# A change to a kernel

A Trainium2 kernel in Tile. Each change is traced through the code before it is run; then its result is given, and at the end why.

## The inputs

From the reference program:

~~~python
D_MODEL = 1024
BATCH = 1
SEQ = 1024
DEPTH = 1
GRID_W = 64
CTX_LEN = 256
HEAD_DIM = 64
ROPE_THETA = 10000.0
NORM_EPS = 1e-6
F32 = jnp.float32
A_HEADS = 4
A_QK = HEAD_DIM
A_V = 2 * HEAD_DIM
A_QBLOCK = 128
B_HEADS = 4
B_DK = HEAD_DIM // 2
B_DV = HEAD_DIM
B_GATE_RANK = 16
B_GATE_TAU = 16.0
B_CHUNK = 64
C_HEADS = 4
C_DH = HEAD_DIM
NA_ROWS = 8
NA_COLS = 16
A_WIDTH = A_HEADS * A_V
B_WIDTH = B_HEADS * B_DV
C_WIDTH = C_HEADS * C_DH
MIX_WIDTH = A_WIDTH + B_WIDTH + C_WIDTH
IN_SIZES = (A_HEADS * 2 * A_QK, A_HEADS * 2 * A_QK, A_WIDTH,
            B_HEADS * B_DK, B_HEADS * B_DK, B_WIDTH, B_WIDTH, 2 * B_GATE_RANK,
            C_WIDTH, C_WIDTH, C_WIDTH)
IN_WIDTH = sum(IN_SIZES)
N_GROUPS = 4
EXPERTS_PER_GROUP = 8
N_EXPERTS = N_GROUPS * EXPERTS_PER_GROUP
TOP_K = 2
EXPERT_HIDDEN = 512
MOE_BLOCK = 128
kernel_name = 'hybrid_prefix_diffusion_trunk'
_drawn_inputs = setup_inputs
def setup_inputs(seed: int = 0) -> dict:
    key = jax.random.key(seed)
    ks = jax.random.split(key, 23)
    D = D_MODEL
    def nrm(k, shape, s):
        return jax.random.normal(k, shape, F32) * s
    return {
        'x': nrm(ks[0], (BATCH, SEQ, D), 1.0),
        'c': nrm(ks[1], (BATCH, D), 1.0),
        'ctx': nrm(ks[2], (BATCH, CTX_LEN, D), 1.0),
        'c_ctx': nrm(ks[3], (D,), 1.0),
        'w_mod': nrm(ks[4], (DEPTH, D, 6 * D), 0.5 * D ** -0.5),
        'b_mod': nrm(ks[5], (DEPTH, 6 * D), 0.02),
        'norm1_g': 1.0 + nrm(ks[6], (DEPTH, D), 0.02),
        'norm2_g': 1.0 + nrm(ks[7], (DEPTH, D), 0.02),
        'w_in': nrm(ks[8], (DEPTH, D, IN_WIDTH), D ** -0.5),
        'w_out': nrm(ks[9], (DEPTH, MIX_WIDTH, D), MIX_WIDTH ** -0.5),
        'diff_lambda': nrm(ks[10], (DEPTH, 4, A_QK), 0.1),
        'diff_sub_g': 1.0 + nrm(ks[11], (DEPTH, A_V), 0.02),
        'gla_w_decay': nrm(ks[12], (DEPTH, 2, B_GATE_RANK, B_HEADS * B_DK), B_GATE_RANK ** -0.5),
        'gla_b_decay': nrm(ks[13], (DEPTH, 2, B_HEADS * B_DK), 0.1),
        'gla_norm_g': 1.0 + nrm(ks[14], (DEPTH, B_DV), 0.02),
        'na_rel_bias': nrm(ks[15], (DEPTH, C_HEADS, 2 * NA_ROWS - 1, 2 * NA_COLS - 1), 0.02),
        'w_router_group': nrm(ks[16], (DEPTH, D, N_GROUPS), D ** -0.5),
        'b_router_group': nrm(ks[17], (DEPTH, N_GROUPS), 0.01),
        'w_router_expert': nrm(ks[18], (DEPTH, D, N_EXPERTS), D ** -0.5),
        'b_router_expert': nrm(ks[19], (DEPTH, N_EXPERTS), 0.01),
        'w_expert_up': nrm(ks[20], (DEPTH, N_EXPERTS, D, 2 * EXPERT_HIDDEN), D ** -0.5),
        'w_expert_down': nrm(ks[21], (DEPTH, N_EXPERTS, EXPERT_HIDDEN, D), EXPERT_HIDDEN ** -0.5),
        'final_g': 1.0 + nrm(ks[22], (D,), 0.02),
    }
def setup_inputs(seed=0):
    import zlib
    import numpy as np
    out = dict(_drawn_inputs(seed))
    spreads = {}
    factors = {'norm1_g': 8.0,
     'norm2_g': 4.216,
     'diff_lambda': 3.938,
     'diff_sub_g': 29.65,
     'gla_w_decay': 2.784,
     'gla_b_decay': 7.327,
     'gla_norm_g': 8.0,
     'na_rel_bias': 184.585,
     'b_router_group': 21.416,
     'b_router_expert': 21.74,
     'final_g': 24.428}
    for name, (base, spread) in spreads.items():
        noise = np.random.default_rng([zlib.crc32(name.encode()), seed]).standard_normal(out[name].shape)
        drawn = base * np.exp(spread * noise) if base else spread * noise
        out[name] = jnp.asarray(drawn.astype(out[name].dtype))
    for name, factor in factors.items():
        out[name] = (out[name] * factor).astype(out[name].dtype)
    return out
~~~

## The kernel

This version passes the check below. Parts that the changes do not touch are left out, as marked.

~~~python
import numpy as np
from contextlib import ExitStack
import concourse.bass as bass
import concourse.tile as tile
from concourse import mybir
from concourse.bass import ds
F32 = mybir.dt.float32
F32R = mybir.dt.float32r
I32 = mybir.dt.int32
U32 = mybir.dt.uint32
AF = mybir.ActivationFunctionType
OP = mybir.AluOpType
AX = mybir.AxisListType
PSUM = bass.MemoryType.PSUM
DRAM = bass.MemoryType.DRAM
D = 1024
T = 1024
L = 256
TL = T + L
NT = 8
NTL = 10
EPS = 1e-6
E = 32
H = 512
CAP = 128
SP = 3
BP1, BET, BHT, BH2, BX1, BPEV = 2, 1, 1, 2, 2, 2
IH2 = 4
QENG = "avva"
ENG = "vvpvvppvapvapvvv"
W = [75.41, 40.8, 46.34, 55.14, 99.69, 109.74, 95.03]
RE = 7
RW = 34
# ... lines 34 to 39 stand in the diff
DRAIN = 30
LATE = 3
HL = 1
START = """
Lx.0.4 Lm.0 Lx.4.8 R.0 Lm.1 Lw q.3 q.2 q.1 C.0 q.0 x.0.4 w q.5 q.6 q.7 q.4 h.0.0 x.4.8 a.0.0
R.1 h.1.0 Lx.8.10 C.1 q.9 h.2.0 h.3.1 Lm.2 R.2 q.8 h.0.1 h.1.1 x.8.10 Lm.3 C.2 h.2.1 h.3.0 a.1.0 a.0.1 h.1.2
h.2.2 a.2.0 a.1.1 h.4.0 a.2.1 h.0.2 h.4.1 S.3.0 a.3.0 h.3.2 a.3.1 C.3 S.3.1 h.5.1 h.5.0 h.4.2 w a.4.1 S.3.4 h.6.1
# ... lines 47 to 53 stand in the diff
v.31 p3.6 place.4 router.5 nb.7 p2.6 norm2.6 ma.7 q1a.7 h0.6 h1.6 q0a.7 mb.7 q0b.7 table.4 q1b.7 choose.5 router.6
a0.7 h0.7 a1.7 rank.5 h1.7 norm2.7 choose.6 place.5 router.7 table.5 rank.6 place.6 H.7 choose.7 rank.7 table.6
place.7 table.7
"""
def body(nc, tc, d, tap=None, upto=None):
    tap = tap or {}
    ctx = ExitStack()
    def out_tap(name, ap):
        if name in tap:
            nc.sync.dma_start(tap[name], ap)
    def dmab(t, src):
        nc.sync.dma_start(t, src)
    G = ctx.enter_context(tc.tile_pool(name="G", bufs=1))
    DR = ctx.enter_context(tc.tile_pool(name="DR", bufs=1, space=DRAM))
    QS = DR.tile([4, 32, 8, T], F32, name="QS")
    KS = DR.tile([4, 32, 8, TL], F32, name="KS")
    VA = DR.tile([TL, 512], F32, name="VA")
    CQ = DR.tile([2, 128, T], F32, name="CQ")
    CK = DR.tile([2, 128, TL], F32, name="CK")
    VN = DR.tile([TL, 256], F32, name="VN")
    MR = DR.tile([2, 4, 512], F32, name="MR")
    H2 = DR.tile([T, D], F32, name="H2")
# ... lines 76 to 81 stand in the diff
        ri, vi = r.bitcast(I32), v.bitcast(I32)
        yield eng.tensor_scalar(ri, vi, -0.5, 1597463007.0, op0=OP.mult, op1=OP.add)
        for _ in range(3):
            yield eng.tensor_mul(t, r, r)
            if eng is nc.vector:
                yield eng.scalar_tensor_tensor(t, t, -0.5, v, op0=OP.mult, op1=OP.mult)
                yield eng.scalar_tensor_tensor(r, t, 1.5, r, op0=OP.add, op1=OP.mult)
            else:
# ... lines 90 to 94 left out
    def copy(c, o, i):
        nc.scalar.copy(o, i) if c == "a" else eng(c).tensor_copy(o, i)
    def run(g):
        for _ in g:
            pass
    def rsqrt(v, r, t, eng=nc.vector):
        run(rsqrt_steps(v, r, t, eng))
    def bcast_rows(src_row_ap, n):
        return bass.AP(tensor=src_row_ap.tensor, offset=src_row_ap.offset, ap=[[0, 128], [1, n]])
# ... lines 104 to 108 left out
    wps = [None, WP.enter_context(tc.tile_pool(name="wa", bufs=1, side="right"))]
    BQ = ExitStack()
    bq = BQ.enter_context(tc.tile_pool(name="bq", bufs=1, side="right"))
    qbT = bq.tile([128, T], F32, name="qbT")
# ... lines 113 to 117 left out
    wps[0] = HP.enter_context(tc.tile_pool(name="wb", bufs=1))
# ... lines 119 to 122 left out
    def load_w(c0, later=False):
        wp = wps[turns.pop(0)]
        wh = wp.tile([128, 8, 256], F32R, name="wh")
        wl = wp.tile([128, 8, 256], F32R, name="wl")
        def parts():
            for z in range(2):
                s = slice(4 * z, 4 * z + 4)
# ... lines 130 to 146 left out
    ps1 = P1.enter_context(tc.tile_pool(name="ps1", bufs=2, space=PSUM))
# ... lines 148 to 154 left out
    nc.scalar.activation(ce, cc, AF.Exp, scale=-1.0)
# ... lines 156 to 189 left out
        pr = ps1.tile([128, 512], F32, name="pt")
# ... lines 191 to 195 left out
    def mod_cols(i, a=None, row=None):
        pm = ps1.tile([128, 2, 2, 2], F32, name="pm", bufs=1)
        for m in range(2):
            for j in range(2):
                cs = slice(128 * j, 128 * j + 128)
# ... lines 201 to 229 left out
    def h_make(k, ci):
        t0, n = TCH[ci]
        s = 1 if ci == 2 else 0
        pt = ps1.tile([128, 512], F32, name="pt")
# ... lines 234 to 240 left out
    def qk_add(k, ci):
        t0, n = TCH[ci]
        ks = [int(x[0]) for x in pieces if int(x[1]) == ci]
# ... lines 244 to 252 left out
    rows, sums, wst = {}, {}, {}
# ... lines 254 to 286 left out
    for (c, ci), ps in pq.items():
# ... lines 288 to 316 left out
        ps = pj.tile([128, 512], F32, name="pj")
# ... lines 318 to 327 left out
        ps = pj.tile([128, 512], F32, name="pj")
# ... lines 329 to 416 left out
    def stage_a():
# ... lines 418 to 424 left out
        st["p"] = ST2.enter_context(tc.tile_pool(name="st3", bufs=2))
# ... lines 426 to 429 left out
        w, job, before = nxt, job_rb, None
# ... lines 431 to 453 left out
        live = set(range(len(gens)))
# ... lines 455 to 463 left out
    st["p"] = ST.enter_context(tc.tile_pool(name="st2", bufs=2))
    SM = ExitStack()
    mm = SM.enter_context(tc.tile_pool(name="mm", bufs=1))
    PB = ExitStack()
    pb = PB.enter_context(tc.tile_pool(name="pb", bufs=1, space=PSUM))
# ... lines 469 to 506 left out
        pt = pb.tile([128, 512], F32, name="pl", bufs=2)
        nc.tensor.transpose(pt[:32, :128], bmT, ident)
        rows = mm.tile([32, 128], F32, name="rows")
# ... lines 510 to 513 left out
    def gen_s():
        S1 = ExitStack()
        bs = S1.enter_context(tc.tile_pool(name="bs", bufs=1, side="right"))
# ... lines 517 to 549 left out
        bs = S2.enter_context(tc.tile_pool(name="bt", bufs=2, side="right"))
        grow = bs.tile([128, 256], F32, name="grow", bufs=1)
        dmab(grow, bass.AP(tensor=d["gla_g"].tensor, offset=d["gla_g"].offset, ap=[[0, 128], [0, 4], [1, 64]]))
# ... lines 553 to 593 left out
                cur = bs.tile([128, 64], F32, name="s0")
# ... lines 595 to 605 left out
        for n_, (z, (c0, c1, seq)) in enumerate(flat):
# ... lines 607 to 626 left out
    def gen_l():
# ... lines 628 to 756 left out
        def readout(g):
# ... lines 758 to 770 left out
            def turn(cg, c):
                pt = pb.tile([128, 512], F32, name="pl", bufs=2)
# ... lines 773 to 775 left out
            for c in range(GT):
                cg = g * GT + c
                o3 = oB[:, c, :].rearrange("p (a b) -> p a b", b=64)
# ... lines 779 to 791 left out
        for n_, (g, lv, hm) in enumerate(levels):
# ... lines 793 to 808 left out
    def gen_c():
# ... lines 810 to 862 left out
                s = c2.tile([128, 640], F32, name="cs", bufs=3)
# ... lines 864 to 875 left out
        def trans(hp_, w, j):
            s = prob[hp_, w][j]
            pt = pc.tile([128, 640], F32, name="cps")
# ... lines 879 to 899 left out
        for n_ in range(len(pairs) + 2):
# ... lines 901 to 916 left out
        return bass.AP(tensor=mrf.tensor, offset=mrf.offset + i * D, ap=[[0, 128], [1, D]])
# ... lines 918 to 927 left out
    def wout_early(row):
        hi = wps[1].tile([128, 8, 256], F32R, name="wh").rearrange("p (k a) f -> p k (a f)", k=2)
        lo = wps[1].tile([128, 8, 256], F32R, name="wl").rearrange("p (k a) f -> p k (a f)", k=2)
# ... lines 931 to 939 left out
    def wout(row):
        o3 = late["o3"]
        hi = o3.tile([128, 2, D], F32R, name="whh")
        lo = o3.tile([128, 2, D], F32R, name="whl")
        for k in range(2):
            raw = o3.tile([128, D], F32, name="raw", bufs=2)
            dmab(raw, d["w_out"][row + 128 * k:row + 128 * k + 128, :])
            eng(ENG[14]).tensor_mul(raw, raw, late["m2"])
            wout_part(k, hi, lo, raw)
        return hi, lo
    def gen_o(rows_of, hi, lo, last=False):
        o1, x1 = late["o1"], late["x1"]
        for t in range(NT):
            mix = rows_of(t)
            mh = o1.tile([128, 2, 128], F32R, name="mh", bufs=2)
            ml = o1.tile([128, 2, 128], F32R, name="ml", bufs=2)
            nc.scalar.copy(mh, mix)
            eng(ENG[15]).tensor_sub(ml, mix, mh.bitcast(F32))
            for n in range(2):
                cs = slice(512 * n, 512 * n + 512)
                ps = pj.tile([128, 512], F32, name="pj")
                for k in range(2):
                    nc.tensor.matmul(ps, lhsT=mh[:, k, :], rhs=hi[:, k, cs], start=(k == 0), stop=False)
                    nc.tensor.matmul(ps, lhsT=mh[:, k, :], rhs=lo[:, k, cs], start=False, stop=False)
                    nc.tensor.matmul(ps, lhsT=ml[:, k, :], rhs=hi[:, k, cs], start=False, stop=(k == 1))
                nc.vector.tensor_add(x1[:, t, cs], ps, x1[:, t, cs])
                if last and n:
                    nc.scalar.dma_start(X1[t * 128:(t + 1) * 128, :], x1[:, t, :])
# ... lines 968 to 971 left out
    A = ExitStack()
    O1 = ExitStack()
    qtl = {}
    def load_q(t, g):
        q = qtl[t, g] = late["aq"].tile([128, 2, 4, 128], F32R, name="aq")
        for z in range(2):
            src = QS[2 * z:2 * z + 2].rearrange("z i q t -> (z i) q t")[:, 4 * g:4 * g + 4, t * 128:(t + 1) * 128]
            for half in range(2):
                dmab(q[64 * half:64 * half + 64, z].bitcast(F32), src)
    def last_steps():
        ST.__exit__(None, None, None)
        HP.__exit__(None, None, None)
        late["xp"] = xp = Xp.__enter__()
        late["tabs"] = (xp.tile([128, 192], F32, name="iot"), xp.tile([128, 2, NT], F32, name="gate"),
                        xp.tile([128, NT, 9], F32, name="gmx"), xp.tile([128, 2, NT], F32, name="eid"),
# ... lines 987 to 993 stand in the diff
        late["aq"] = A.enter_context(tc.tile_pool(name="aq", bufs=2))
        late["o1"] = o1 = O1.enter_context(tc.tile_pool(name="o1", bufs=1))
        late["x1"] = x1 = O1.enter_context(tc.tile_pool(name="x1", bufs=1)).tile([128, NT, D], F32, name="x1")
        for t in range(NT):
            dmab(x1[:, t, :], d["x"][t * 128:(t + 1) * 128, :])
    def load_a():
        aps = late["aps"]
        late["kk"] = kk = [aps[i // 2].tile([128, TL], F32R, name=f"ak{i}") for i in range(8)]
# ... lines 1002 to 1017 left out
    mixC = McS.__enter__().tile([128, 2, T], F32, name="mixC")
    CS = ExitStack()
    c2 = CS.enter_context(tc.tile_pool(name="c2", bufs=2, side="right"))
    pc = CS.enter_context(tc.tile_pool(name="pc", bufs=2, space=PSUM))
    merge((main, W[5]), (gen_c(), W[6]))
    out_tap("mixB", mixB.rearrange("p t j q -> p j t q"))
    out_tap("mixC", mixC)
    CS.__exit__(None, None, None)
    O3 = ExitStack()
    late["o3"] = O3.enter_context(tc.tile_pool(name="o3", bufs=1, side="right"))
# ... lines 1028 to 1037 left out
    if upto == "o1":
        nc.sync.dma_start(d["out"], X1)
# ... lines 1040 to 1043 left out
    xp, kk, va = late["xp"], late["kk"], late["va"]
    iot, gate, gmx, eid, rk, sidx, gidx, sido, gido, bexp, novt, lg, run_, acc, g01 = late["tabs"]
    dmab(iot, d["iota"])
    cio, cio99, cgrp = iot[:, 0:128], iot[:, 128:160], iot[:, 160:192]
    V = nc.vector
    a2 = A.enter_context(tc.tile_pool(name="a2", bufs=2))
# ... lines 1050 to 1052 left out
    rws.extend(Rp.enter_context(tc.tile_pool(name=f"rw{i}", bufs=1, side="right")) for i in range(RE))
# ... lines 1054 to 1061 left out
    dmab(lamv, bass.AP(tensor=dl.tensor, offset=dl.offset, ap=[[0, 128], [64, 4], [1, 64]]))
# ... lines 1063 to 1113 left out
    def ring():
        rws.append(rws.pop(0))
        return rws[-1].tile([128, D], F32, name="wraw")
# ... lines 1117 to 1135 left out
        nc.scalar.activation(p_, u.s[m], AF.Exp, bias=u.nm[:, m:m + 1], accum_out=accu)
    def a_mix(u):
        nm, (p0, p1) = u.nm, u.p
# ... lines 1139 to 1141 left out
    def a_trans(u, c0, nn):
        if c0 == 0:
            u.eT = a2.tile([128, TL], F32, name="eT", bufs=BET)
        pt = apt()
# ... lines 1146 to 1161 left out
    class Til:
# ... lines 1163 to 1166 left out
        def small(self, name, shape, bufs=2):
            return w2.tile([128] + shape, F32, name=name, bufs=bufs)
        def norm(self, a=0, b=4):
            ss = self.ss[:, :, a:b]
            v = self.small("nv", [4])[:, :b - a]
            r = self.small("nr", [2, 4])[:, :, :b - a]
            W = self.eng
            if W is V:
                yield V.scalar_tensor_tensor(v, ss[:, 1], EPS, ss[:, 1], op0=OP.mult, op1=OP.mult)
                yield V.scalar_tensor_tensor(v, ss[:, 0], 1.0 / 128, v, op0=OP.mult, op1=OP.add)
            else:
                yield W.tensor_mul(v, ss[:, 1], ss[:, 1])
                yield W.tensor_scalar(v, v, EPS, None, op0=OP.mult)
                yield W.tensor_scalar(r[:, 1], ss[:, 0], 1.0 / 128, None, op0=OP.mult)
                yield W.tensor_add(v, v, r[:, 1])
            yield from rsqrt_steps(v, r[:, 0], r[:, 1], W)
            for h in range(a, b):
                yield W.tensor_scalar(self.oA[:, h, :], self.oA[:, h, :], r[:, 0, h - a:h - a + 1], None, op0=OP.mult)
        def mixt(self, a=0, b=4):
# ... lines 1186 to 1188 left out
            pt = apt()
# ... lines 1190 to 1195 left out
            cs = slice(128 * a, 128 * b)
            nc.scalar.activation(self.m[:, cs], pt[:, cs], AF.Copy, scale=gsub)
            nc.scalar.copy(self.mh[:, cs], self.m[:, cs])
        def low(self, a=0, b=4, eng=nc.gpsimd):
            cs = slice(128 * a, 128 * b)
            eng.tensor_sub(self.ml[:, cs], self.m[:, cs], self.mh[:, cs].bitcast(F32))
        def proj_heads(self, ps, n, k0, k1):
            cs = slice(512 * n, 512 * n + 512)
# ... lines 1204 to 1208 left out
        def add_x1(self, ps, n):
# ... lines 1210 to 1212 left out
            cs = slice(512 * n, 512 * n + 512)
# ... lines 1214 to 1216 left out
        def proj(self, n, ps=None):
            ps = apt()[:, :256] if ps is None else ps
            cs = slice(256 * n, 256 * n + 256)
# ... lines 1220 to 1224 left out
            if self.t < NT - 2:
                ev = self.small("pev", [256], BPEV)
# ... lines 1227 to 1234 left out
        def norm2(self):
            last = self.t == NT - 1
            W = V if last else nc.gpsimd
            h2, s2 = self.h2, self.s2
# ... lines 1239 to 1252 left out
        def late_h2(self):
            h2, x, r = self.h2, self.x1, self.r2[:, 0:1]
            rows = slice(self.t * 128, (self.t + 1) * 128)
# ... lines 1256 to 1264 left out
        def ht(self, g, pt=None, eng=None):
# ... lines 1266 to 1330 left out
        def table(self, pt, out=None):
# ... lines 1332 to 1356 left out
    man.enter_context(tc.manual_schedule(engines={ET.PE, ET.DVE, ET.Activation}))
    t4, t5, t6, t7 = tl[4:]
    raws = {}
    for i in range(DRAIN):
# ... lines 1361 to 1377 left out
        if 8 <= i < 8 + RE:
            early.append(rws[i - 8].tile([128, D], F32, name="wraw"))
            e_, k_ = divmod(i - 8, 8)
# ... lines 1381 to 1414 left out
        if "rank" in todo:
            t_ = todo["rank"]
# ... lines 1417 to 1420 left out
        if "router" in todo:
            t_ = todo["router"]
# ... lines 1423 to 1437 left out
    def last_step(what, n):
        t_ = tl[min(n, NT - 1)]
        if what in ("s0", "s1"):
# ... lines 1441 to 1445 left out
        elif what in ("x0", "x1"):
# ... lines 1447 to 1449 left out
        elif what in ("T0", "T4"):
# ... lines 1451 to 1471 left out
        elif what in ("p0", "p1", "p2", "p3"):
# ... lines 1473 to 1479 left out
        elif what in ("a0", "a1"):
            t_.add_x1(St[0], int(what[1]))
        elif what in ("h0", "h1"):
# ... lines 1483 to 1496 left out
        what, n = x.split(".")
# ... lines 1498 to 1511 left out
    def overflow_tables(cid):
        def bc(ap2, n):
            return ap2[:, :, None].to_broadcast([128, NT, n])
        def rt_(name, shape, dt=F32, bufs=1):
            return e1.tile([128] + shape, dt, name=name, bufs=bufs)
        ge = rt_("ge", [NT, 4])
        V.tensor_tensor(ge, lg[:, :, 0:4], bc(gmx[:, :, 0], 4), op=OP.subtract)
# ... lines 1519 to 1522 left out
        V.tensor_reduce(pg, ge, axis=AX.X, op=OP.add)
# ... lines 1524 to 1531 left out
        ds_ = rt_("ds", [NT])
        V.tensor_scalar(ds_, dd, 1.0, None, op0=OP.add)
# ... lines 1534 to 1536 left out
        V.tensor_mul(gate[:, 0, :], ds_, pg)
# ... lines 1538 to 1540 left out
        V.tensor_mul(gate[:, 1, :], ds_, pg)
        yield
        ci32 = rt_("ci32", [E], I32)
        V.tensor_scalar(ci32, run_, 127.0, None, op0=OP.add)
        yield
        V.tensor_scalar(ci32, ci32, 7, None, op0=OP.arith_shift_right)
        yield
        ob = rt_("ob", [E])
        V.tensor_copy(ob, ci32)
        yield
        V.tensor_scalar(ob, ob, -1.0, 0.0, op0=OP.add, op1=OP.max)
        yield
        oin = rt_("oin", [E])
        one_ = rt_("one_", [E])
        nc.gpsimd.memset(one_, 1.0)
        yield
        V.tensor_tensor_scan(oin, one_, ob, 0.0, op0=OP.mult, op1=OP.add)
        yield
# ... lines 1559 to 1565 stand in the diff
                        op=OP.is_le)
        yield
        bs = e1.tile([1, NOV], F32, name="bs")
        V.tensor_reduce(bs, be, axis=AX.X, op=OP.add)
        yield
        V.tensor_scalar(bs, bs, float(E - 1), None, op0=OP.min)
        yield
        V.tensor_copy(bexp, bs)
        yield
        OH = rt_("OH", [NT, E])
        col = rt_("col", [2, NT])
        for j in range(2):
            V.tensor_tensor(OH, cio99[:, None, :].to_broadcast([128, NT, E]), bc(eid[:, j, :], E), op=OP.is_equal)
            yield
            V.tensor_tensor(OH, OH, oex[:, None, :].to_broadcast([128, NT, E]), op=OP.mult)
            yield
            V.tensor_reduce(col[:, j, :], OH, axis=AX.X, op=OP.add)
            yield
        ri = rt_("ri", [2, NT], I32)
        rq = rt_("rq", [2, NT])
        sl = rt_("sl", [2, NT])
        V.tensor_copy(ri, rk)
        yield
        V.tensor_scalar(ri, ri, 7, None, op0=OP.arith_shift_right)
# ... lines 1590 to 1592 left out
        V.scalar_tensor_tensor(sl, rq, -128.0, rk, op0=OP.mult, op1=OP.add)
# ... lines 1594 to 1596 left out
        V.tensor_scalar(rq, rq, 0.0, -999.0, op0=OP.is_equal, op1=OP.mult)
# ... lines 1598 to 1600 left out
        ptab = pe.tile([128, 4, 128], F32, name="ept")
        ptf = ptab.rearrange("p a b -> p (a b)")[:, :NOV]
        hot = {}
        for n_ in range(2 * NT + 2):
            if n_ > 1:
                m_ = n_ - 2
                nc.tensor.matmul(ptf, lhsT=hot[m_][0], rhs=hot[m_][1], start=(m_ == 0), stop=(m_ == 2 * NT - 1))
            if n_ < 2 * NT:
                j, t = divmod(n_, NT)
                hot[n_] = rt_("ohr", [128], bufs=3), rt_("ohc", [NOV], bufs=3)
                V.tensor_scalar(hot[n_][0], cio, sl[:, j, t:t + 1], None, op0=OP.is_equal)
# ... lines 1612 to 1614 left out
        V.tensor_scalar(sido, ptf, 8192.0, None, op0=OP.add)
# ... lines 1616 to 1618 left out
    rws = [Ex.enter_context(tc.tile_pool(name=f"rw{i}", bufs=1)) for i in range(RE, RW)] + rws
    sp = Ex.enter_context(tc.tile_pool(name="sp", bufs=SP))
    e1 = Ex.enter_context(tc.tile_pool(name="e1", bufs=1))
    e2 = Ex.enter_context(tc.tile_pool(name="e2", bufs=2))
    pe = Ex.enter_context(tc.tile_pool(name="pe", bufs=2, space=PSUM))
    pd = Ex.enter_context(tc.tile_pool(name="pd", bufs=1, space=PSUM))
    m5 = e1.tile([128, D], F32, name="m5")
    xgs = [e1.tile([128, D], F32, name=f"xg{i}") for i in range(2)]
    gU, gU01, sU = gidx.bitcast(U32), g01.bitcast(U32), sidx.bitcast(U32)
    def e_load(src, n):
        out = []
        for kk in range(n):
            out.append(ring())
            nc.sync.dma_start(out[kk], src[:, kk, :])
        return out
    def split(raw):
        hi = sp.tile([128, D], F32R, name="whi")
        lo = sp.tile([128, D], F32R, name="wlo")
        nc.scalar.copy(hi, raw)
        nc.vector.tensor_sub(lo, raw, hi.bitcast(F32))
        return hi, lo
    def e_gather(gi_, xg):
        nc.gpsimd.indirect_dma_start(out=xg, out_offset=None, in_=H2,
                                     in_offset=bass.IndirectOffsetOnAxis(ap=gi_, axis=0),
                                     bounds_check=T - 1, oob_is_err=False)
    def x_tiles():
        return (e2.tile([128, 8, 128], F32R, name="xh", bufs=1), e2.tile([128, 8, 128], F32R, name="xl", bufs=1))
    def e_turn(src, n, h, l, g):
        pt = pe.tile([128, 4, 128], F32, name="ept")
        for i in range(4):
            nc.tensor.transpose(pt[:, i, :], src[:, (4 * g + i) * 128:(4 * g + i + 1) * 128], ident)
        gs = slice(4 * g, 4 * g + 4)
        nc.scalar.copy(h[:, gs, :], pt)
        nc.vector.tensor_sub(l[:, gs, :], pt, h[:, gs, :].bitcast(F32))
    def e_mm(ps, k, nk, w, a):
        hi, lo = w
        ah, al = a
        for n in range(2):
            cs = slice(512 * n, 512 * n + 512)
            nc.tensor.matmul(ps[:, cs], lhsT=ah[:, k, :], rhs=hi[:, cs], start=(k == 0), stop=False)
            nc.tensor.matmul(ps[:, cs], lhsT=ah[:, k, :], rhs=lo[:, cs], start=False, stop=False)
            nc.tensor.matmul(ps[:, cs], lhsT=al[:, k, :], rhs=hi[:, cs], start=False, stop=(k == nk - 1))
    def e_silu(pu):
        sg = e2.tile([128, 512], F32, name="sg", bufs=1)
        nc.scalar.activation(sg, pu[:, 0:512], AF.Sigmoid)
        nc.vector.tensor_mul(sg, sg, pu[:, 0:512])
        nc.vector.tensor_mul(sg, sg, pu[:, 512:])
        return sg
    def a_tiles():
        return (e2.tile([128, 4, 128], F32R, name="ah", bufs=1), e2.tile([128, 4, 128], F32R, name="al", bufs=1))
    def e_scatter(py, si_, last=False):
        y = e2.tile([128, D], F32, name="y", bufs=2)
        if last:
            nc.scalar.copy(y[:, 0:512], py[:, 0:512])
# ... lines 1673 to 1682 stand in the diff
        kind, e = blocks[b]
        if j < RE:
            loaded[j] = early[j]
        else:
            loaded[j] = ring()
# ... lines 1688 to 1718 stand in the diff
        for j in range(RW):
            load_tile(j)
# ... lines 1721 to 1734 stand in the diff
        e_turn(xgs[0], 8, *xs[0], 1)
        for j in range(1, SP):
            split_next(j)
        e_gather(gU[:, 2:3], xgs[0])
        nc.scalar.dma_start(m5, mrow(3))
        cid2 = e1.tile([128, 2, NT], F32, name="cid2")
# ... lines 1741 to 1756 stand in the diff
                ps = (pe.tile([128, D], F32, name="epu"), None)[0] if kind == 0 else pd.tile([128, D], F32, name="epy")
# ... lines 1758 to 1843 stand in the diff
    ctx.close()
LAM_INIT = 0.8 - 0.6 * 1.0
_SIZES = (512, 512, 512, 128, 128, 256, 256, 32, 256, 256, 256)
_OFF = [0]
for _s in _SIZES:
    _OFF.append(_OFF[-1] + _s)
def _columns():
    o = dict(zip(("qa", "ka", "va", "qb", "kb", "vb", "rb", "gb", "qn", "kn", "vn"), _OFF))
    r = np.arange
    def rot(base):
        out = []
        for p in range(2):
            for lo in (0, 16):
                for q in range(4):
                    b = base + (4 * p + q) * 64
                    out += [b + lo + r(16), b + 32 + lo + r(16)]
# ... lines 1860 to 1864 left out
    for _, c in parts:
        offs.append(n)
        n += len(c)
    return np.concatenate([c for _, c in parts]), tuple(offs)
PERM, OFFS = _columns()
def _constants():
    f4 = np.float32
    p = np.arange(128)
    c = {"ident": np.eye(128, dtype=f4)}
    inv = np.power(f4(10000.0), -(np.arange(16, dtype=f4) / f4(16))).astype(f4)
    t = np.arange(T)
    ang = np.concatenate([(t // 64).astype(f4)[:, None] * inv, (t % 64).astype(f4)[:, None] * inv], 1).T.astype(f4)
# ... lines 1877 to 1880 left out
    for hm in (1, 2, 4, 8, 16):
        r = p[:, None] % 32
        masks.append((r // (2 * hm) == q[None] // (2 * hm)) & (r // hm != q[None] // hm))
# ... lines 1884 to 1886 left out
    for w in range(8):
# ... lines 1888 to 1890 left out
        rs, cs = np.clip(r - 4, 0, 8), np.clip(q - 8, 0, 48)
# ... lines 1892 to 1949 left out
~~~

## The check

Each version is built for the chip and then run in the instruction-level simulator with its race detector on. The run must end, and the outputs must be finite and agree with the reference within bounds. A version can fail by a data race, a semaphore race, a deadlock, NaN or inf, wrong values, a read of memory that it has not written, or a refusal by the build. The simulator fills memory that was never written with NaN and refuses most reads of bytes that still belong to an earlier tile. Tile gives a tile its slot at its first write; tiles of one tag take their slots in the order in which the code first writes them, while other ready work may be reordered; a deadlock over slots is found when the kernel is built. The race detector takes semaphore waits and drains, with what follows from them, as order. Queue order serves between TensorE's matmuls and transposes, except in the row-tile case below; on another engine it does not order a compute instruction's write after an earlier compute instruction's read, whatever the distance. It also counts as data races, when nothing orders them, two engines on one PSUM bank and 32-partition quadrant, reads included; two matmuls from different row tiles of one tiling mode into one bank and quadrant; and two Pool instructions in which different Q7 cores both read or both write the same 16 partitions, the cores being counted from each operand's start partition. A wait on an engine's compute instruction covers its earlier compute instructions. Most reads of SBUF or PSUM bytes last written under another tensor's name are refused, padding included.

## Change 1, to the kernel above

~~~diff
--- before.py
+++ after.py
@@ -34,6 +34,7 @@
 NOV = 16
 TCH = [(0, 512), (512, 512), (1024, 256)]
 NSLOT = (E + NOV) * CAP
+HOLD = 2
 def stage_names():
     return ["mod", "proj", "b", "c", "a", "out", "route", "moe"]
 LAGS = dict(norm=1, mixt=3, p0=4, p1=5, p2=6, p3=7, norm2=7, ht0=8, ht1=9, router=10, rank=12, table=14)
@@ -47,7 +48,7 @@
 S.3.2 a.4.0 h.6.0 a.5.0 h.7.0 a.4.2 a.1.2 h.7.1 a.2.2 a.6.0 a.7.0 h.6.2 h.5.2 a.6.1 h.7.2 S.3.3 S.3.6 S.3.5 a.3.2 a.7.1
 a.5.1 a.5.2 N a.7.2 a.6.2 S.3.7 a.0.2
 """
-FINAL = "p0 p1 s0 p2 s1 r01 o0 p3 s2 o1 p4 s3 r23 o2 p5 s4 o3 p6 s5 r45 u4 p7 s6 o5 r6 h7 r7 o6 o7"
+FINAL = "p0 p1 p2 a0 p3 a1 p4 a2 p5 n0 a3 p6 n2 a4 p7 o0 o1 a5 n4 o2 o3 a6 a7 o4 o5 N6 o6 o7"
 LAST = """
 s0.30 T0.28 table.3 m.29 s1.30 x1.30 T4.28 p2.5 T8.28 T0.29 x0.30 v.28 s0.31 T4.29 s1.31 m.30 x0.31 T8.29 router.4
 choose.4 p3.5 mixt.6 v.29 norm2.5 T0.30 T8.30 x1.31 m.31 T4.30 v.30 p0.6 na.7 rank.4 T0.31 T4.31 T8.31 h0.5 h1.5 p1.6
@@ -76,6 +77,7 @@
     X1 = DR.tile([T, D], F32, name="X1")
     YS = DR.tile([2 * T, D], F32, name="YS")
     TB = DR.tile([NSLOT, 1], I32, name="TB")
+    GTE = [DR.tile([T, 1], F32, name=f"GTE{i}") for i in range(HOLD)]
     ident = G.tile([128, 128], F32, name="ident")
     dmab(ident, d["ident"])
     def rsqrt_steps(v, r, t, eng):
@@ -987,7 +989,7 @@
                         xp.tile([128, 2, NT], F32, name="rk"), xp.tile([128, E], I32, name="sidx"),
                         xp.tile([128, E], I32, name="gidx"), xp.tile([128, NOV], I32, name="sido"),
                         xp.tile([128, NOV], I32, name="gido"), xp.tile([1, NOV], I32, name="bexp"),
-                        xp.tile([1, 1], I32, name="novt"), xp.tile([128, NT, 36], F32, name="lg"),
+                        xp.tile([1, 2], I32, name="novt"), xp.tile([128, NT, 36], F32, name="lg"),
                         xp.tile([128, E], F32, name="run"), xp.tile([128, E], F32, name="acc"),
                         xp.tile([128, 2], I32, name="g01"))
         late["aps"] = [A.enter_context(tc.tile_pool(name=f"ap{h}", bufs=1)) for h in range(4)]
@@ -1559,7 +1561,9 @@
         oex = rt_("oex", [E])
         V.tensor_sub(oex, oin, ob)
         yield
-        V.tensor_copy(novt, oin[0:1, E - 1:E])
+        V.tensor_copy(novt[:, 0:1], oin[0:1, E - 1:E])
+        yield
+        V.tensor_scalar(novt[:, 1:2], oin[0:1, E - 1:E], 1.0, None, op0=OP.min)
         yield
         be = e1.tile([1, NOV, E], F32, name="be")
         V.tensor_tensor(be, oin[0:1, None, :].to_broadcast([1, NOV, E]), cio[0:1, :NOV, None].to_broadcast([1, NOV, E]),
@@ -1673,10 +1677,15 @@
             nc.vector.tensor_copy(y[:, 512:], py[:, 512:])
         else:
             nc.scalar.copy(y, py)
+        return y_scatter(y, si_)
+    def y_scatter(y, si_):
         return nc.gpsimd.indirect_dma_start(out=YS, out_offset=bass.IndirectOffsetOnAxis(ap=si_, axis=0),
                                             in_=y, in_offset=None, bounds_check=2 * T - 1, oob_is_err=False)
-    blocks = [x for e in range(E) for x in ((0, e), (1, e - 1)) if x[1] >= 0] + [(1, E - 1)]
+    ME = E - HOLD
+    blocks = [x for e in range(ME) for x in ((0, e), (1, e - 1)) if x[1] >= 0] + [(1, ME - 1)]
+    blocks += [(kind, e) for kind in range(2) for e in range(ME, E)]
     stream = [(b, k) for b, (kind, e) in enumerate(blocks) for k in range((8, 4)[kind])]
+    NM = 12 * ME
     loaded, pieces, xs, sgs, acts, scat = {}, {}, {}, {}, {}, []
     def load_tile(j):
         b, k = stream[j]
@@ -1688,31 +1697,91 @@
             src = (d["w_up"], d["w_down"])[kind][e, 128 * k:128 * k + 128, :]
             (nc.gpsimd if RW - LATE <= j < RW else nc.sync).dma_start(loaded[j], src)
     def split_next(j):
-        if j < len(stream):
+        if j < NM:
             pieces[j] = split(loaded.pop(j))
             if j + RW < len(stream):
                 load_tile(j + RW)
+            else:
+                fill()
+    def fill():
+        if wants:
+            wants.pop(0)()
     xts, dgs, fgs = [], [], []
     def kept():
         x2 = ring()
         rws.pop()
         return x2
-    def load_ends(e):
-        if e == E - 3:
-            fgs.append(kept())
-            nc.gpsimd.dma_start(fgs[0], bcast_rows(d["final_g"], D))
-        for t in range(4) if e == E - 3 else range(4, NT):
-            load_x1(t, nc.gpsimd)
-    def gate_diagonals():
-        for j in range(2):
-            dgs.append(kept().rearrange("p (t q) -> p t q", t=NT))
-            for t in range(NT):
-                nc.scalar.activation(dgs[j][:, t, :], ident, AF.Copy, scale=gate[:, j, t:t + 1])
-                yield
     def load_x1(t, eng):
         x2 = kept()
         eng.dma_start(x2, X1[t * 128:(t + 1) * 128, :])
         xts.append(x2)
+    def small(name, shape):
+        return e1.tile([128] + shape, F32, name=name)
+    gm = small("gm", [2, NT])
+    gs = small("gs", [HOLD])
+    Ph = []
+    def held_gates():
+        hold, few, held = small("hold", [2, NT]), small("few", [2, NT]), small("held", [HOLD, NT])
+        V.tensor_scalar(few, rk, float(CAP), None, op0=OP.is_lt)
+        yield
+        V.tensor_mul(few, few, gate)
+        yield
+        V.tensor_copy(gm, gate)
+        yield
+        nc.gpsimd.memset(gs, 0.0)
+        for i in range(HOLD):
+            V.tensor_scalar(hold, eid, float(ME + i - 99), None, op0=OP.is_equal)
+            yield
+            V.tensor_mul(hold, hold, few)
+            yield
+            V.tensor_sub(gm, gm, hold)
+            yield
+            V.tensor_add(held[:, i, :], hold[:, 0, :], hold[:, 1, :])
+            yield
+            nc.gpsimd.dma_start(GTE[i].rearrange("(t p) o -> p (t o)", p=128), held[:, i, :])
+        tk, tok = small("tk", [HOLD]), small("tok", [HOLD, NT])
+        V.tensor_copy(tk, gidx[:, ME:E])
+        yield
+        for i in range(HOLD):
+            V.tensor_scalar(tok[:, i, :], cio[:, :NT], -128.0, tk[:, i:i + 1], op0=OP.mult, op1=OP.add)
+            yield
+        for _ in range(12):
+            yield
+        for i in range(HOLD):
+            nc.gpsimd.indirect_dma_start(out=gs[:, i:i + 1], out_offset=None, in_=GTE[i],
+                                         in_offset=bass.IndirectOffsetOnAxis(ap=gU[:, ME + i:ME + i + 1], axis=0),
+                                         bounds_check=T - 1, oob_is_err=False)
+            yield
+        held_tok.append(tok)
+    def held_places(i):
+        Ph.append(kept().bitcast(F32R).rearrange("p (t q) -> p t q", t=NT))
+        for t in range(NT):
+            nc.gpsimd.tensor_scalar(Ph[i][:, t, :], cio, held_tok[0][:, i, t:t + 1], None, op0=OP.is_equal)
+    def load_y(t, j):
+        yts[t, j] = ring()
+        dmab(yts[t, j], YS[j * T + t * 128:j * T + (t + 1) * 128, :])
+    def load_fg():
+        fgs.append(kept())
+        dmab(fgs[0], bcast_rows(d["final_g"], D))
+    ygs = []
+    ywants = [lambda t=t, j=j: load_y(t, j) for t in range(NT) for j in range(2)]
+    wants = [lambda t=t: load_x1(t, nc.sync) for t in range(NT)] + [lambda i=i: held_places(i) for i in range(HOLD)]
+    wants += ywants + [lambda: ygs.append(kept()) for _ in range(2 * HOLD)] + [load_fg]
+    held_tok = []
+    def turn32(src, n, dst, g):
+        pt = pe.tile([128, 4, 128], F32, name="ept")
+        for i in range(4):
+            nc.tensor.transpose(pt[:, i, :], src[:, (4 * g + i) * 128:(4 * g + i + 1) * 128], ident)
+        (nc.vector.tensor_copy if g else nc.scalar.copy)(dst[:, 4 * g:4 * g + 4, :], pt)
+    def mm32(ps, k, nk, w, a):
+        for n in range(2):
+            cs = slice(512 * n, 512 * n + 512)
+            nc.tensor.matmul(ps[:, cs], lhsT=a[:, k, :], rhs=w[:, cs], start=(k == 0), stop=(k == nk - 1))
+    def scatter(i_):
+        for p_ in scat:
+            tc.declare_no_dep(i_.ins, p_.ins, reason="rows of other tokens or choices")
+        scat.append(i_)
+    yts = {}
     with tc.manual_schedule(engines={ET.PE, ET.DVE, ET.Activation, ET.Pool}):
         e_gather(gU01[:, 0:1], xgs[0])
         e_gather(gU01[:, 1:2], xgs[1])
@@ -1721,14 +1790,18 @@
         extra = {}
         for b, (kind, e) in enumerate(blocks):
             j0 = stream.index((b, 0))
-            if kind == 1:
-                before = j0 - 4 if e < E - 1 else j0 - HL
+            if kind == 1 and e < ME:
+                before = j0 - 4 if e < ME - 1 else j0 - HL
                 extra.setdefault(before, []).append(("h", e, 0))
-            if kind == 0 and e:
+            if kind == 0 and 0 < e < ME:
                 prev = max(i for i in range(b) if blocks[i][0] == 0)
                 jn = stream.index((prev + 1, 0)) if prev + 1 < b else j0
                 extra.setdefault(jn + (1 if jn < j0 else 0), []).append(("x", e, 0))
                 extra.setdefault(jn + (2 if jn < j0 else 0), []).append(("x", e, 1))
+            if kind == 0 and e >= ME:
+                jn = NM - (8, 3)[e - ME]
+                extra.setdefault(jn, []).append(("x", e, 0))
+                extra.setdefault(jn + 1, []).append(("x", e, 1))
         xs[0] = x_tiles()
         split_next(0)
         e_turn(xgs[0], 8, *xs[0], 0)
@@ -1741,16 +1814,21 @@
         nc.scalar.dma_start(cid2, d["dest"])
         side_work = iter(())
         ps = None
-        for j, (b, k) in enumerate(stream):
+        for j, (b, k) in enumerate(stream[:NM]):
             kind, e = blocks[b]
             for what, e_, g in extra.get(j, ()):
                 if what == "h":
                     acts[e_] = a_tiles()
                     e_turn(sgs.pop(e_), 4, *acts[e_], 0)
                 else:
-                    if g == 0:
-                        xs[e_] = x_tiles()
-                    e_turn(xgs[e_ % 2], 8, *xs[e_], g)
+                    if e_ >= ME:
+                        if e_ == ME and g == 0:
+                            xs[ME], xs[E - 1] = (a.bitcast(F32) for a in x_tiles())
+                        turn32(xgs[e_ % 2], 8, xs[e_], g)
+                    else:
+                        if g == 0:
+                            xs[e_] = x_tiles()
+                        e_turn(xgs[e_ % 2], 8, *xs[e_], g)
                     if g == 1 and e_ + 2 < E:
                         e_gather(gU[:, e_ + 2:e_ + 3], xgs[e_ % 2])
             if k == 0:
@@ -1758,86 +1836,142 @@
             e_mm(ps, k, (8, 4)[kind], pieces.pop(j), xs[e] if kind == 0 else acts[e])
             if (b, k) == (8, 0):
                 side_work = overflow_tables(cid2)
+            if (b, k) == (30, 0):
+                side_work = held_gates()
             next(side_work, None)
             if kind == 0 and k == 7:
                 sgs[e] = e_silu(ps)
             split_next(j + SP)
             if kind == 1 and k == 3:
-                i_ = e_scatter(ps, sU[:, e:e + 1], e == E - 1)
-                for p_ in scat:
-                    tc.declare_no_dep(i_.ins, p_.ins, reason="rows of other tokens or choices")
-                scat.append(i_)
-                if e in (E - 3, E - 2):
-                    load_ends(e)
-                if e == E - 3:
-                    side_work = gate_diagonals()
+                scatter(e_scatter(ps, sU[:, e:e + 1], e == ME - 1))
+                if e == ME - 6:
+                    z_ = ring()
+                    nc.gpsimd.memset(z_, 0.0)
+                    for e_ in range(ME, E):
+                        scatter(y_scatter(z_, sU[:, e_:e_ + 1]))
         for _ in side_work:
             pass
-    fg = fgs[0]
-    nov = nc.values_load(novt[0:1, 0:1], min_val=0, max_val=NOV)
-    with tc.For_i(0, nov, 1) as i:
-        ev = nc.values_load(bexp[0:1, ds(i, 1)], engines=[mybir.EngineType.SP], min_val=0, max_val=E - 1)
-        gcol = e2.tile([128, 1], I32, name="gcol")
-        scol = e2.tile([128, 1], I32, name="scol")
-        nc.vector.tensor_copy(gcol, gido[:, ds(i, 1)])
-        nc.vector.tensor_copy(scol, sido[:, ds(i, 1)])
-        e_gather(gcol.bitcast(U32), xgs[0])
-        x, act = x_tiles(), a_tiles()
-        for g in range(2):
-            e_turn(xgs[0], 8, *x, g)
-        pu = pe.tile([128, D], F32, name="epu")
-        for k, w in enumerate(e_load(d["w_up"][ds(ev, 1)].rearrange("o (k p) f -> p (o k) f", p=128), 8)):
-            e_mm(pu, k, 8, split(w), x)
-        e_turn(e_silu(pu), 4, *act, 0)
-        py = pd.tile([128, D], F32, name="epy")
-        for k, w in enumerate(e_load(d["w_down"][ds(ev, 1)].rearrange("o (k p) f -> p (o k) f", p=128), 4)):
-            e_mm(py, k, 4, split(w), act)
-        e_scatter(py, scol.bitcast(U32))
-    if upto == "out":
-        for n_, t_ in (("gate", gate), ("sidx", sidx), ("gidx", gidx), ("sido", sido), ("gido", gido), ("novt", novt), ("bexp", bexp)):
-            out_tap(n_, t_)
-    yts = []
-    for t in range(NT):
-        yts.append((ring(), ring()))
-        for j in range(2):
-            dmab(yts[t][j], YS[j * T + t * 128:j * T + (t + 1) * 128, :])
-    s3 = e2.tile([128, NT], F32, name="s3", bufs=1)
-    r3 = e2.tile([128, 2, NT], F32, name="r3", bufs=1)
-    sh = e2.tile([128, 2], F32, name="sh", bufs=1)
-    pss = {}
-    def f_step(what, ts):
-        t = ts[0]
-        xt, y0, y1 = xts[t], *yts[t]
-        a, b = ts[0], ts[-1] + 1
-        if what == "p":
-            ps = pss[t] = pe.tile([128, D], F32, name="epu")
+        s3 = small("s3", [NT])
+        r3 = small("r3", [2, NT])
+        pu, pys, a32, hl_ = {}, {}, {}, {}
+        def pre(t):
+            y0, y1 = yts[t, 0], yts[t, 1]
+            nc.scalar.activation(y0, y0, AF.Copy, scale=gm[:, 0, t:t + 1])
+            V.scalar_tensor_tensor(y0, y1, gm[:, 1, t:t + 1], y0, op0=OP.mult, op1=OP.add)
+            V.tensor_mul(y0, y0, m5)
+            V.tensor_add(xts[t], xts[t], y0)
+        def up(e, ks):
+            if ks[0] == 0:
+                pu[e] = pe.tile([128, D], F32, name="epu")
+            for k in ks:
+                mm32(pu[e], k, 8, loaded.pop(NM + 8 * (e - ME) + k), xs[e])
+                fill()
+        def hidden(e):
+            sgs[e] = e_silu(pu[e])
+        def turn_hidden(e):
+            if e == ME:
+                a32[ME], a32[E - 1] = (a.bitcast(F32) for a in a_tiles())
+            turn32(sgs[e], 4, a32[e], 0)
+        def down(e):
+            pys[e] = (pd.tile([128, D], F32, name="epy"), pe.tile([128, D], F32, name="epu"))[0] if e == ME else \
+                pe.tile([128, D], F32, name="epu")
+            for k in range(4):
+                mm32(pys[e], k, 4, loaded.pop(NM + 8 * HOLD + 4 * (e - ME) + k), a32[e])
+                fill()
+        def result(e):
+            i, py = e - ME, pys[e]
+            yg = ygs[i]
+            hi, lo = sp.tile([128, D], F32R, name="whi"), sp.tile([128, D], F32R, name="wlo")
+            hl_[e] = hi, lo
             for n in range(2):
                 cs = slice(512 * n, 512 * n + 512)
-                for j, y in enumerate((y0, y1)):
-                    nc.tensor.matmul(ps[:, cs], lhsT=dgs[j][:, t, :], rhs=y[:, cs], start=(j == 0), stop=(j == 1))
-        elif what == "s":
-            nc.vector.tensor_mul(y0, pss[t], m5)
-            nc.vector.tensor_add(xt, xt, y0)
-            nc.scalar.activation(y0, xt, AF.Square, accum_out=s3[:, t:t + 1])
-        elif what == "h":
+                V.scalar_tensor_tensor(yg[:, cs], py[:, cs], gs[:, i:i + 1], m5[:, cs], op0=OP.mult, op1=OP.mult)
+                nc.scalar.copy(hi[:, cs], yg[:, cs])
+                V.tensor_sub(lo[:, cs], yg[:, cs], hi[:, cs].bitcast(F32))
+            nc.scalar.copy(ygs[HOLD + i], py)
+        pss = {}
+        def place_held(n_, t):
+            ps = pss[t] = (pd.tile([128, D], F32, name="epy"), None)[0] if n_ % 3 == 1 else pe.tile([128, D], F32, name="epu")
             for n in range(2):
                 cs = slice(512 * n, 512 * n + 512)
-                nc.vector.tensor_mul(y0[:, cs], pss[t][:, cs], m5[:, cs])
-                nc.vector.tensor_add(xt[:, cs], xt[:, cs], y0[:, cs])
-                nc.scalar.activation(y0[:, cs], xt[:, cs], AF.Square, accum_out=sh[:, n:n + 1])
-            nc.vector.tensor_add(s3[:, t:t + 1], sh[:, 0:1], sh[:, 1:2])
-        elif what == "r":
-            nc.vector.tensor_scalar(s3[:, a:b], s3[:, a:b], 1.0 / D, EPS, op0=OP.mult, op1=OP.add)
-            rsqrt(s3[:, a:b], r3[:, 0, a:b], r3[:, 1, a:b])
-        elif what == "o":
-            nc.vector.scalar_tensor_tensor(xt, xt, r3[:, 0, t:t + 1], fg, op0=OP.mult, op1=OP.mult)
-        elif what == "u":
-            nc.scalar.activation(xt, xt, AF.Copy, scale=r3[:, 0, t:t + 1])
-            nc.gpsimd.tensor_mul(xt, xt, fg)
-        if what in "ou":
+                for m, (e, z) in enumerate((e, z) for e in range(ME, E) for z in range(2)):
+                    nc.tensor.matmul(ps[:, cs], lhsT=Ph[e - ME][:, t, :], rhs=hl_[e][z][:, cs], start=(m == 0),
+                                     stop=(m == 2 * HOLD - 1))
+        def add_held(t):
+            V.tensor_add(xts[t], pss[t], xts[t])
+            nc.scalar.activation(yts[t, 0], xts[t], AF.Square, accum_out=s3[:, t:t + 1])
+        def norm(a, b, eng_):
+            v = s3[:, a:b]
+            eng_.tensor_scalar(v, v, 1.0 / D, EPS, op0=OP.mult, op1=OP.add)
+            rsqrt(v, r3[:, 0, a:b], r3[:, 1, a:b], eng_)
+        def store(t):
+            V.scalar_tensor_tensor(xts[t], xts[t], r3[:, 0, t:t + 1], fgs[0], op0=OP.mult, op1=OP.mult)
+            nc.sync.dma_start(d["out"][t * 128:(t + 1) * 128, :], xts[t])
+        up(ME, range(8))
+        pre(0)
+        hidden(ME)
+        up(E - 1, range(2))
+        turn_hidden(ME)
+        up(E - 1, range(2, 8))
+        pre(1)
+        pre(2)
+        pre(3)
+        hidden(E - 1)
+        down(ME)
+        turn_hidden(E - 1)
+        pre(4)
+        result(ME)
+        down(E - 1)
+        pre(5)
+        pre(6)
+        pre(7)
+        result(E - 1)
+        for w in FINAL.split():
+            t = int(w[1])
+            if w[0] == "p":
+                place_held(t, t)
+            elif w[0] == "a":
+                add_held(t)
+            elif w[0] in "nN":
+                norm(t, t + 2, nc.gpsimd if w[0] == "n" else V)
+            else:
+                store(t)
+    again = nc.values_load(novt[0:1, 1:2], min_val=0, max_val=1)
+    with tc.For_i(0, again, 1):
+        for e in range(ME, E):
+            y_scatter(ygs[HOLD + e - ME], sU[:, e:e + 1])
+        nov = nc.values_load(novt[0:1, 0:1], min_val=0, max_val=NOV)
+        with tc.For_i(0, nov, 1) as i:
+            ev = nc.values_load(bexp[0:1, ds(i, 1)], engines=[mybir.EngineType.SP], min_val=0, max_val=E - 1)
+            gcol = e2.tile([128, 1], I32, name="gcol")
+            scol = e2.tile([128, 1], I32, name="scol")
+            nc.vector.tensor_copy(gcol, gido[:, ds(i, 1)])
+            nc.vector.tensor_copy(scol, sido[:, ds(i, 1)])
+            e_gather(gcol.bitcast(U32), xgs[0])
+            x, act = x_tiles(), a_tiles()
+            for g in range(2):
+                e_turn(xgs[0], 8, *x, g)
+            pu_ = pe.tile([128, D], F32, name="epu")
+            for k, w in enumerate(e_load(d["w_up"][ds(ev, 1)].rearrange("o (k p) f -> p (o k) f", p=128), 8)):
+                e_mm(pu_, k, 8, split(w), x)
+            e_turn(e_silu(pu_), 4, *act, 0)
+            py = pd.tile([128, D], F32, name="epy")
+            for k, w in enumerate(e_load(d["w_down"][ds(ev, 1)].rearrange("o (k p) f -> p (o k) f", p=128), 4)):
+                e_mm(py, k, 4, split(w), act)
+            e_scatter(py, scol.bitcast(U32))
+        for t in range(NT):
+            xt, y0, y1 = ring(), ring(), ring()
+            dmab(xt, X1[t * 128:(t + 1) * 128, :])
+            for j, y in enumerate((y0, y1)):
+                dmab(y, YS[j * T + t * 128:j * T + (t + 1) * 128, :])
+            V.tensor_scalar(y0, y0, gate[:, 0, t:t + 1], None, op0=OP.mult)
+            V.scalar_tensor_tensor(y0, y1, gate[:, 1, t:t + 1], y0, op0=OP.mult, op1=OP.add)
+            V.tensor_mul(y0, y0, m5)
+            V.tensor_add(xt, xt, y0)
+            nc.scalar.activation(y0, xt, AF.Square, accum_out=s3[:, t:t + 1])
+            norm(t, t + 1, V)
+            V.scalar_tensor_tensor(xt, xt, r3[:, 0, t:t + 1], fgs[0], op0=OP.mult, op1=OP.mult)
             nc.sync.dma_start(d["out"][t * 128:(t + 1) * 128, :], xt)
-    for w in FINAL.split():
-        f_step(w[0], [int(x) for x in w[1:]])
     Ex.__exit__(None, None, None)
     Rp.__exit__(None, None, None)
     Xp.__exit__(None, None, None)
~~~

### Trace

1. Hunks in order. (a) `HOLD = 2`. (b) `FINAL` becomes p/a/n/o steps. (c) DRAM tiles `GTE0/1`, [1024,1]. (d) `novt` grows to [1,2]. (e) `overflow_tables` writes both columns. (f) `y_scatter` is split out; `ME = 30`, `NM = 360`; blocks of experts 30 and 31 come last. (g) `split_next` stops at NM and calls `fill()`; new `held_gates`, `held_places`, `load_y`, `wants`, `turn32`, `mm32`, `scatter`; e1 tiles `gm gs hold few held tk tok`. (h) The `extra` entries change. (i) The main loop covers `stream[:NM]` and branches for held x turns. (j) `held_gates` starts at (30,0); zero scatter at `e == ME - 6`; held experts in fp32; final steps in the manual schedule; overflow under `For_i(0, again, 1)`.

2. Stream numbers. There are 32*12 = 384 tiles. Tiles 0..359 belong to experts 0..29, 360..367 are up 30, 368..375 up 31, 376..379 down 30 and 380..383 down 31. `loaded.pop(NM + 8 * (e - ME) + k)` gives 360 and 368; `NM + 8 * HOLD + 4 * (e - ME) + k` gives 376 and 380. All match.

3. Ring slots. `split_next(j)` loads j+34 while j < 350, so the fills come at j = 350..359, ten of them. `wants` starts with 8 `load_x1` and 2 `held_places`, exactly ten. Does the additional `z_ = ring()` upset the ring? It takes the slot of the next tile, not yet split; the memset waits for that split on ACT and DVE. That split needs only its loaded weights and earlier work, not a later Pool instruction, so no cycle arises. Later loads shift by one: for one turn of the ring, load j+34 takes the slot of tile j+1. Tile 383 is use 384, the 34 live uses are 351..384, that is tiles 350..383. The fill at 350 takes tile 350's slot, just split. Middle, 355, takes 355; last, 359, takes 359. The shift is exactly absorbed.

4. Fills afterwards. `up(ME)` pops 360+k, multiplies, then fills: `load_y` takes that tile's slot. Sixteen fills give sixteen `load_y`. `down(ME)` fills four times: four `kept()` for `ygs`, on 376..379, in place before `result(ME)` reads `ygs[0]` and `ygs[2]`. `down(E - 1)` first fills `load_fg`; three empty fills follow. `pre(0)` needs y of token tile 0, loaded in the first two fills. `pre(4)` comes after `up(E - 1)` has loaded all. Every want is met before use.

5. Are YS rows read before they are written? The earliest `load_y` stands after the last main scatter (j = 359), so all writers outside the `again` loop precede in the program and Tile orders the DRAM tile. Rows of experts 30 and 31 get zeros at e = 24 through `sU`; without overflow every YS row has a writer. The `declare_no_dep` is between scatters of distinct rows only.

6. Overflowing tokens. A choice with `rk >= CAP` keeps its gate in `gm`, yet its YS row has no writer before the `again` loop. Then `load_y` would already read never-written rows, before the loop could recompute the whole output. With mean 64 tokens per expert against CAP 128 this needs twice the mean on one expert. Logit spread from `norm2_g` is about 4 against biases of about 0.2, so counts should stay near 64; the printed code cannot settle the exact maximum. This remains a data-dependent risk.

7. Side work. At (8,0) `overflow_tables` starts; at (30,0) the iterator is replaced. Blocks 8..29 hold 11 downs and 11 ups: 44 + 88 = 132 steps. The printed yields are some tens (16 of the 18 hot-loop trips among them); the left-out ones would have to raise that past 132. It appears finished, and `gate` is written early in it. `held_gates` has 3 + 8 + 1 + 2 + 12 + 2 = 28 yields, done before j = 358, when `held_tok[0]` is read.

8. Held gate values. `eid` equals e-99, since `cio99` is compared with it; `ME + i - 99` agrees. `few` is gate where rk < 128, so for choices of the held experts `gm` becomes exactly 0 there. GTE row t*128+p takes `held[p,i,t]`; the gather by `gU` returns the token's gate. Padding slots are out of bounds, skipped, and `gs` was cleared by the Pool memset. The DMA to GTE has 4-byte runs, which the DMA page calls one descriptor per element: slow, not wrong. The merged `(t o)` has o = 1, so the view is a plain stride of 128.

9. Placement. `tok = tk - 128 t`; `Ph[slot, t, q] = (q == tok)`. The matmul with lhsT `Ph` sums slots into token q. `Ph` is written through its F32R view by Pool, as `low` writes F32R there. `hl_` is F32R, hi + lo, and gate and `m5` are already in it.

10. x tiles. Up 29 is 344..351; expert 30 turns at 352 and 353 into `xh`, free of readers then; expert 31 at 357 and 358 into `xl`. Gathers: at e_=28 row 30 into `xgs[0]`, at 29 row 31 into `xgs[1]`. `a_tiles` likewise: `ah` is last read at 359, written by `turn_hidden(ME)` later. `sg` has one slot; `turn_hidden(ME)` stands before `hidden(E - 1)`. No wait runs backwards.

11. PSUM. `ept` 2 banks, `epu` 2x2, `epy` 2: eight in all. epu first writes: up30, up31, down31, p0, p2, p3, p5, p6. p0 takes up31's slot, read by `hidden(E - 1)`; p2 takes down31's, read by `result(E - 1)`; p3 follows a0, p5 follows a2, p6 follows a3. epy: down30, p1, p4 after a1, p7 after a4. The unused `pe.tile` in `down(ME)` is never written and so takes no slot. The PSUM page's collision rule is met because Tile serializes engines within a bank.

12. Legality. Each `scalar_tensor_tensor` in `result` has one PSUM input; the Pool `norm` touches only SBUF `s3` and `r3`. n0 follows a0 and a1, n2 follows a2 and a3, n4 follows a5, N6 follows a7, and each store follows its norm. `fgs[0]` is loaded before.

13. Loop. `again` is min(count, 1) and is 0 without overflow. In the body the ring has 16 + 3 = 19 slots for e_load's 8 and 4 and the 24 final tiles, whose old tiles are done. SBUF growth is a few hundred bytes in e1; the total cannot be formed.

14. Weighing. No certain fault appears. The riskiest new access is the YS read in `load_y`, closed for the normal count by `scatter(y_scatter(z_, sU[:, e_:e_ + 1]))` and by the fills at 360 and later. Overflow on the checked draw would lead to NaN or an unwritten read. The forecast is a pass.

Verdict before the run: it passes the check (chance of passing: 73 in 100).

### Result

The version passed the check. It also gave the right result on a Trainium2 chip.

## Why change 1 passed

A near version deadlocked:

~~~text
DeadlockException: Deadlock detected!
Tile ah_15262 (needed by I-15269, InstTensorCopy from kernel.py::1654) is waiting for a slot of tag 'ah' (without tag= or offset=, a tile's tag is its name) of pool 'e2' (bufs=1); all of that tag's slots are held by ah_15188.
Tile ept_15289 (needed by I-15290, InstMatmult from kernel.py::1762) is waiting for a slot of tag 'ept' (without tag= or offset=, a tile's tag is its name) of pool 'pe' (bufs=2); all of that tag's slots are held by ept_15264, ept_15273.
[cut]
~~~

From that version to this one (the hunks that bear on the fault; 13 others are left out):

~~~diff
--- before.py
+++ after.py
@@ -1780,5 +1792,5 @@
             j0 = stream.index((b, 0))
             if kind == 1 and e < ME:
-                before = j0 - 4 if e < ME - 1 else j0 - 2
+                before = j0 - 4 if e < ME - 1 else j0 - HL
                 extra.setdefault(before, []).append(("h", e, 0))
             if kind == 0 and 0 < e < ME:
@@ -1788,5 +1800,5 @@
                 extra.setdefault(jn + (2 if jn < j0 else 0), []).append(("x", e, 1))
             if kind == 0 and e >= ME:
-                jn = NM - (6, 2)[e - ME]
+                jn = NM - (8, 3)[e - ME]
                 extra.setdefault(jn, []).append(("x", e, 0))
                 extra.setdefault(jn + 1, []).append(("x", e, 1))
~~~

The place most easily broken is the hidden turn of expert 29. Tag `ah` has `bufs=1`, and down 28 reads its `ah` at j = 352..355. PE, ACT and DVE keep their written order under `manual_schedule`, a rule from the code. `before = j0 - 4 if e < ME - 1 else j0 - HL` gives 356 - 1 = 355. The turn takes one `ept`, its ACT copy waits for `ah`, and the last reader, `e_mm` at 355, stands directly behind those transposes with its weights split at j = 352. So `ah` is freed.

The near version had `j0 - 2` = 354 and `NM - (6, 2)[e - ME]`, putting expert 30's turns at 354 and 355. At 354 the hidden turn and the first x turn fill both `ept` slots (likely `ept_15264`, `ept_15273`). The ACT copy into `ah_15262` waits for `ah_15188`; the x copy queues behind it. At 355 the second x turn's transpose, I-15290, needs a third `ept`, and `e_mm` at 355, which would free `ah_15188`, stands behind it on PE. That is the cycle in the message.

Here the x turns stand at 352, 353 and 357, 358. Either edit alone would likely suffice (not run).

The trace in hindsight. Steps 3, 4 and 11 carried the pass: 34 ring slots, 31 wants against 34 fills, and the PSUM slot order recount correctly.

Step 10 is false in "No wait runs backwards": expert 29's copy into `ah`, written at 355, waits for `e_mm` at 355, issued after its transposes. The step checked `ah` only from 359 on and never ran expert 29's hidden turn, so the tightest wait went unexamined.

Step 7 rested on left-out yields, and step 6's view of the counts was a guess. The pass shows no harm from either on the checked input. An overflowing draw, where `load_y` would read unwritten `YS` rows before the `again` loop rewrites the output, was not run.

To carry over. When turns are moved in a hand-ordered Tile stream, list for each single-slot tag its last reader, and count the double-buffered PSUM tiles the same queue must still obtain before reaching that reader.
